# A change to a kernel

A Trainium2 kernel in raw Bass. Each change is traced through the code before it is run; then its result is given, and at the end why.

## The inputs

From the reference program:

~~~python
D_MODEL = 1024
BATCH = 1
SEQ = 1024
DEPTH = 1
DEC_BATCH = 1
DEC_SEQ = 64
PAST_LEN = 128
CHUNK = 64
HEAD_DIM = 64
MIX_WIDTH = D_MODEL
W_A = MIX_WIDTH // 2
W_B = MIX_WIDTH - W_A
H_A = W_A // HEAD_DIM
H_B = W_B // HEAD_DIM
N_PREV_CHUNKS = 8
BAND_CHUNKS = N_PREV_CHUNKS + 1
BAND_PAST = N_PREV_CHUNKS * CHUNK
REL_CLIP = 128
N_REL = 2 * REL_CLIP + 1
Q_BLOCK = 128
N_GROUPS = 4
EXPERTS_PER_GROUP = 8
N_EXPERTS = N_GROUPS * EXPERTS_PER_GROUP
TOP_K_IN_GROUP = 2
D_EXPERT = D_MODEL // 4
IN_COLS = 3 * W_A + H_A + 3 * W_B
SPLITS = (W_A, 2 * W_A, 3 * W_A, 3 * W_A + H_A, 3 * W_A + H_A + W_B, 3 * W_A + H_A + 2 * W_B)
N_MOD = 6
RMS_EPS = 1e-6
ATTN_SCALE = HEAD_DIM ** -0.5
FORGET_BIAS_INIT = 3.0
kernel_name = 'hymba_fox_chunkband_hmoe_stream_step'
~~~

The reference program's inputs, by name, type and shape:

~~~text
x_prompt: float32 [1, 1024, 1024]
x_sample: float32 [1, 64, 1024]
cache_k_a: float32 [1, 1, 128, 8, 64]
cache_v_a: float32 [1, 1, 128, 8, 64]
cache_logf_a: float32 [1, 1, 128, 8]
cache_k_b: float32 [1, 1, 128, 8, 64]
cache_v_b: float32 [1, 1, 128, 8, 64]
c_prompt: float32 [1, 1024]
c_sample: float32 [1, 1024]
w_ada: float32 [1, 1024, 6144]
b_ada: float32 [1, 6144]
norm_mix: float32 [1, 1024]
norm_ffn: float32 [1, 1024]
w_in: float32 [1, 1024, 3080]
b_fgate: float32 [1, 8]
rel_bias: float32 [1, 8, 257]
onorm_a: float32 [1, 512]
onorm_b: float32 [1, 512]
w_out: float32 [1, 1024, 1024]
w_router_group: float32 [1, 1024, 4]
b_router_group: float32 [1, 4]
w_router_expert: float32 [1, 1024, 32]
b_router_expert: float32 [1, 32]
w_gate: float32 [1, 32, 1024, 256]
w_up: float32 [1, 32, 1024, 256]
w_down: float32 [1, 32, 256, 1024]
norm_final: float32 [1024]
~~~

## The kernel

This version passes the check below. Parts that the changes do not touch are left out, as marked.

~~~python
from contextlib import ExitStack
import concourse.bass as bass
from concourse import mybir
F32 = mybir.dt.float32
F32R = mybir.dt.float32r
I32 = mybir.dt.int32
ALU = mybir.AluOpType
ACT = mybir.ActivationFunctionType
AX = mybir.AxisListType
P = 128
D = 1024
NC = D // P
SEQ, DEC, PAST = 1024, 64, 128
NT = SEQ // P
# ... lines 15 to 44 left out
K_ID, K_ONES = 0, P
# ... lines 46 to 81 left out
class Scope:
# ... lines 83 to 85 left out
    def sb(self, name, shape, dt=F32):
        return self.ctx.enter_context(self.nc.sbuf_tensor(f"{self.name}_{name}_sb", shape, dt))
    def ps(self, name, shape, dt=F32):
        return self.ctx.enter_context(self.nc.psum_tensor(f"{self.name}_{name}_ps", shape, dt))
    def sem(self, name):
        self.sems.append(self.ctx.enter_context(self.nc.semaphore(f"{self.name}_{name}_sem")))
# ... lines 92 to 95 left out
    def __call__(self, ins, wait=True):
# ... lines 97 to 100 left out
def build(nc, a, o):
    with ExitStack() as ctx:
# ... lines 103 to 106 left out
        rows_all = keep.sb("rows_all", [P, NT + 1, D])
# ... lines 108 to 110 left out
        k = dict(
            waited=waited,
            consts=consts, vecs=vecs, mod=mod, rows_all=rows_all,
# ... lines 114 to 178 left out
def modulate_in(nc, s, a, o, k, hT, w_split):
# ... lines 180 to 184 left out
    w_ada = [k["rows_all"][:, 4 * j:4 * j + 4, :].rearrange("p t (a n) -> p (t a) n", a=2) for j in range(2)]
    w_ada += [s.sb("w_ada", [P, NC, D // 2])[:, :, :]]
    far = k["rows_all"][:, NT, :].bitcast(I32)
# ... lines 188 to 223 left out
    def _(sp):
# ... lines 225 to 262 left out
    def _(pool):
# ... lines 264 to 279 left out
    def _(act):
# ... lines 281 to 347 left out
    def _(pe):
        ident = consts[:, K_ID:K_ID + P]
# ... lines 350 to 360 left out
        def transpose_x(t):
# ... lines 362 to 366 left out
            for c in range(NC):
                ins = pe.transpose(xT_ps[j][:, c, 0:r], x[0:r, t, c * P:(c + 1) * P], ident[0:r, 0:r])
# ... lines 369 to 418 left out
    def _(dve):
# ... lines 420 to 501 left out
def attention(nc, s, a, o, k, hT, w_parts):
    consts, rows_all, vecs, mod = k["consts"], k["rows_all"], k["vecs"], k["mod"]
    ident = consts[:, K_ID:K_ID + P]
# ... lines 505 to 521 left out
    wo_raw, wo_hi = (rows_all[:, 0:NT, pair_columns(n)] for n in (ALL - 1, ALL - 2))
    gate_rows = rows_all[0:GATE_ROWS, NT, pair_columns(ALL - 1)]
# ... lines 524 to 530 left out
    def late_w(n):
        j = W_HOME[n]
        return rows_all[:, 4 * j:4 * j + 4, :].rearrange("p t (a n) -> p (t a) n", a=2)
# ... lines 534 to 606 left out
    def _(sp):
# ... lines 608 to 639 left out
        def store(n, name, rows, stored):
            sp.wait_ge(pT_out, turn["rows", n, PIECES.index((K if name == "k" else V, 2))] + 1)
            t0 = NT - o["k_b_prompt"].shape[0] // P if banded(n) else 0
            dst = o[f"{name}_{group(n)}_prompt"][:, columns(n)]
            sp.dma_start(dst.rearrange("(t p) n -> p t n", p=P), rows[:, t0:NT, :]).then_inc(stored, 16)
            sp.dma_start(o[f"{name}_{group(n)}_sample"][:, columns(n)], rows[0:DEC, NT, :]).then_inc(stored, 16)
# ... lines 646 to 712 left out
    def _(pool):
# ... lines 714 to 731 left out
        def normalise(n, t0, t1):
# ... lines 733 to 736 left out
            for lo, hi in ((t0, min(t1, NT)), (max(t0, NT), t1)):
                if lo < hi:
                    r = rows_of(lo)
                    heads = rows_all[0:r, lo:hi, pair_columns(n)].rearrange("p t (h n) -> p t h n", n=HD)
# ... lines 741 to 770 left out
    def _(pe):
# ... lines 772 to 789 left out
        def to_rows(n, p):
# ... lines 791 to 795 left out
            for m in range(3):
                r = rows_of(3 * c + m)
                ins = pe.transpose(pT_ps[e % 2][0:r, m, :], exact[:, m * P:m * P + r], ident)
            ins.then_inc(pT_ready, 1)
        def cache_columns(n):
# ... lines 801 to 803 left out
            pe.transpose(pT_ps[e % 2][:, 0, :], cache_k[:, :], ident).then_inc(pT_ready, 1)
        def gate_columns():
# ... lines 806 to 808 left out
            pe.transpose(pT_ps[e % 2][0:GATE_ROWS, 0, :], mod[:, G1:G2 + 1, :, :].rearrange("p s c n -> p (s c n)"), ident)\
              .then_inc(pT_ready, 1)
        def scores(n, at):
            t, r, kb, wide, _ = tile(n, at)
# ... lines 813 to 838 left out
        def transpose(n, at, h):
            t, r, kb, _, u = tile(n, at)
            pe.wait_ge(exp_done, 2 * u + h + 1)
            for quad, (b0, b1) in enumerate(quads(n, at)):
                e = turn["probs", n, at, h, quad]
                pe.wait_ge(pT_out, e - 1)
                for b in range(b0, b1):
                    m = kb[b][1]
                    ins = pe.transpose(pT_ps[e % 2][0:m, b - b0, 0:r], probs[h][0:r, b * P:b * P + m], ident[0:r, 0:r])
                ins.then_inc(pT_ready, 1)
        def values(n, at):
            t, r, kb, _, u = tile(n, at)
# ... lines 851 to 856 left out
            for b, (_, m, vt) in enumerate(kb):
# ... lines 858 to 862 left out
        def back(n, at):
            t, r, _, _, u = tile(n, at)
            pe.wait_ge(oT_out, u + 1)
            pe.transpose(o_ps[0:r, P:2 * P], oT[:, 0:r], ident).then_inc(back_ready, 1)
        def logf_columns():
# ... lines 868 to 870 left out
            for t in range(TILES):
                r = rows_of(t)
                ins = pe.transpose(pT_ps[e % 2][0:r, 0, 8 * t:8 * t + 8], (z[:, t * P:t * P + P] if t < NT else z_end), ident[0:8, 0:8])
# ... lines 874 to 921 left out
    def _(dve):
# ... lines 923 to 980 left out
        def move_pT(n, at, h):
            t, r, kb, _, u = tile(n, at)
# ... lines 983 to 1036 left out
        for n in range(ALL):
            for at in range(TILES):
# ... lines 1039 to 1052 left out
                t, r, _, _, u = tile(n, at)
# ... lines 1054 to 1057 left out
    def _(act):
# ... lines 1059 to 1089 left out
        def columns_out(n, at):
            t, r, _, _, u = tile(n, at)
            act.wait_ge(o_ready, u + 1)
            act.activation(oT[:, 0:r], o_ps[:, 0:r], ACT.Copy).then_inc(oT_out, 1)
        def rows_out(n, at):
            t, r, _, _, u = tile(n, at)
# ... lines 1096 to 1101 left out
            for h in range(2):
                ins = act.activation(rows_all[0:r, t, first + HD * h:first + HD * h + HD],
# ... lines 1104 to 1106 left out
        def head_squares(n, at):
            t, r, _, _, u = tile(n, at)
# ... lines 1109 to 1116 left out
            for h in range(2):
                ins = act.activation(squares[0:r, h, :], rows_all[0:r, t, first + HD * h:first + HD * h + HD], ACT.Square,
# ... lines 1119 to 1163 left out
def mix_out(nc, s, a, o, k):
    consts, rows_all, route = k["consts"], k["rows_all"], k["route"]
    waited = k["waited"]
    ident = consts[:, K_ID:K_ID + P]
# ... lines 1168 to 1172 left out
    earlier = s.sb("earlier", [P, P])
# ... lines 1174 to 1186 left out
    before = s.sb("before", [P, NE])
# ... lines 1188 to 1221 left out
    def _(sp):
# ... lines 1223 to 1246 left out
    def _(pool):
# ... lines 1248 to 1259 left out
        for t in range(TILES):
            r = rows_of(t)
            if not late(t):
                pool.wait_ge(x_ld, 16 * (t + 1))
                pool.wait_ge(y_used, t + 1)
                pool.tensor_tensor(rows_all[0:r, t, :], y[0:r, :], x[0:r, :], ALU.add).then_inc(x1_done, 1)
# ... lines 1266 to 1276 left out
    def _(pe):
        def transpose_o(t):
# ... lines 1279 to 1281 left out
            for c in range(NC):
                ins = pe.transpose(oT_ps[:, c, 0:r], rows_all[0:r, t, c * P:(c + 1) * P], ident[0:r, 0:r])
# ... lines 1284 to 1297 left out
        def transpose_h(t):
# ... lines 1299 to 1302 left out
            for c in range(NC):
                ins = pe.transpose(h2T_ps[:, c, 0:r], h2[0:r, c * P:(c + 1) * P], ident[0:r, 0:r])
            ins.then_inc(h2T_ready, 1)
        def route(t):
            r, (_, g) = rows_of(t), group(t)
# ... lines 1308 to 1352 left out
        for m in range(2):
            lane = slice(BLOCK * m, BLOCK * m + BLOCK)
            pe.matmul(h2T_ps[lane, 0, 0:LOOK], cols[:, m:m + 1].to_broadcast([P, BLOCK]), ident[:, 0:LOOK],
                      start=True, stop=True)
        for m in range(2):
            pe.matmul(y_ps[0:1, m * LOOK:(m + 1) * LOOK], cols[:, 2 + m:3 + m], ident[:, 0:LOOK], start=True, stop=True)
        pe.matmul(y_ps[0:1, T_ROUNDS:T_ROUNDS + 1], cols[:, 4:5], ident[:, 0:1], start=True, stop=True)\
          .then_inc(table_ready, 1)
    @block.scalar
    def _(act):
# ... lines 1363 to 1384 left out
        def square(t):
# ... lines 1386 to 1389 left out
            act.activation(y[0:r, :], rows_all[0:r, t, :], ACT.Square, accum_out=ms[0:r, :]).then_inc(xsq_done, 1)
# ... lines 1391 to 1402 left out
    def _(dve):
# ... lines 1404 to 1408 left out
        def gated(t):
# ... lines 1410 to 1415 left out
            if late(t):
                dve.wait_ge(x_ld, 16 * (t + 1))
                dve.wait_ge(y_used, t + 1)
                dve.tensor_tensor(rows_all[0:r, t, :], y[0:r, :], x[0:r, :], ALU.add).then_inc(x1_done, 1)
# ... lines 1420 to 1423 left out
        def scale_h2(t):
# ... lines 1425 to 1429 left out
            dve.scalar_tensor_tensor(h2[0:r, :], rows_all[0:r, t, :], rstd[0:r, 0:1], a2[0:r, cond_of(t), :],
# ... lines 1431 to 1549 left out
def experts(nc, s, a, o, k):
# ... lines 1551 to 1553 left out
    ident = consts[:, K_ID:K_ID + P]
# ... lines 1555 to 1564 left out
    gu_all_ps = s.ps("gu", [P, 2, 512])
    gu_ps = [gu_all_ps[:, j, :] for j in range(2)]
# ... lines 1567 to 1569 left out
    rows_all = k["rows_all"]
# ... lines 1571 to 1573 left out
    sum_ps = [xT_ps[:, :, :].rearrange("p c n -> p (c n)"), gu_all_ps[:, :, :].rearrange("p c n -> p (c n)"), y_ps[:, :]]
# ... lines 1575 to 1619 left out
    def _(sp):
# ... lines 1621 to 1666 left out
    @block.gpsimd
    def _(pool):
        def listing(p):
            pool.indirect_dma_start(entry[:, p, :], None, k["lists"], bass.IndirectOffsetOnAxis(ap=at[:, p:p + 1], axis=0),
                                    bounds_check=LISTS - 1, oob_is_err=False).then_inc(listed[p % 4], 16)
        def gather(p):
            pool.wait_ge(listed[p % 4], 16 * (p // 4 + 1))
            pool.indirect_dma_start(x[p % 3][:, :], None, k["h2"], bass.IndirectOffsetOnAxis(ap=entry[:, p, 0:1], axis=0),
                                    bounds_check=TOK - 1, oob_is_err=False).then_inc(gathered[p % 3], 16)
        for p in range(3):
            listing(p)
        for j in range(3):
            pool.memset(x[j][:, :], 0.0).then_inc(x_zeroed, 1)
        pool.wait_ge(x_zeroed, 3)
        for p in range(3):
            gather(p)
        for p in range(3, 6):
            listing(p)
        pool.memset(half[:, :], -0.5).then_inc(half_set, 1)
        n = look(pool, T_ROUNDS, 0, 1, ROUNDS)
        def gather_ahead(p):
            pool.wait_ge(xT_ready, p - 2)
            gather(p)
        gather_ahead(3)
        listing(6)
        gather_ahead(4)
        def body(p, n):
            following(pool, p + 5, n, lambda: gather_ahead(p + 5))
            pool.wait_ge(y_out_act, p + 1)
            pool.wait_ge(y_out_dve, p + 1)
            pool.indirect_dma_start(k["yrows"], bass.IndirectOffsetOnAxis(ap=entry[:, p, 1:2], axis=0), y[p % 2][:, :], None,
                                    bounds_check=2 * TOK - 1, oob_is_err=False).then_inc(scattered[p % 2], 16)
            following(pool, p + 7, n, lambda: listing(p + 7))
        in_rounds(pool, n, body)
        pool.wait_ge(half_set, 1)
        for t in range(TILES):
            r = rows_of(t)
            pool.wait_ge(sq_done, t + 1)
            pool.tensor_scalar(ms[0:r, t:t + 1], ms[0:r, t:t + 1], 1.0 / D, EPS, ALU.mult, ALU.add).then_inc(ms_done, 1)
            pool.wait_ge(ms_done, t + 1)
            pool.tensor_tensor(rstd[0:r, t:t + 1], ms[0:r, t:t + 1], half[0:r, :], ALU.pow).then_inc(rstd_done, 1)
    @block.tensor
    def _(pe):
        def transpose_x(p):
            pe.wait_ge(gathered[p % 3], 16 * (p // 3 + 1))
            for c in range(NC):
                ins = pe.transpose(xT_ps[:, c, :], x[p % 3][:, c * P:(c + 1) * P], ident)
            ins.then_inc(xT_ready, 1)
        def gate_up(p):
            slot = look(pe, T_SLOT, p, 0, SLOTS - 1)
            need = look(pe, T_NEED, p, 1, NE)
            alone(pe, loaded, need, waited)
            pe.wait_ge(gu_ld[p % 3], 16 * (p // 3 + 1))
            pe.wait_ge(xT_out_act, p + 1)
            pe.wait_ge(xT_out_dve, p + 1)
            for c in range(NC):
                pe.matmul(gu_ps[p % 2][LANE[0], :], xT[:, c, LANE[0]],
                          a_gu[:, bass.ds(slot, 1), c, :].rearrange("p a n -> p (a n)"),
                          start=(c == 0), stop=(c == NC - 1))
                ins = pe.matmul(gu_ps[p % 2][LANE[1], :], xT[:, c, LANE[1]], b_gu[p % 3][:, c, :],
                                start=(c == 0), stop=(c == NC - 1))
            ins.then_inc(gu_ready, 1)
        def transpose_hidden(p):
            pe.wait_ge(hidden_done, p + 1)
            for c in range(2):
                ins = pe.transpose(hT_ps[:, c * P:(c + 1) * P], gate[:, c * P:(c + 1) * P], ident)
            ins.then_inc(hT_ready, 1)
        def down(p):
            slot = look(pe, T_SLOT, p, 0, SLOTS - 1)
            pe.wait_ge(dn_ld[p % 2], 16 * (p // 2 + 1))
            pe.wait_ge(hT_out, p + 1)
            if p:
                pe.wait_ge(y_out_act, p)
                pe.wait_ge(y_out_dve, p)
            for n in range(2):
                half = slice(512 * n, 512 * n + 512)
                for c in range(2):
                    pe.matmul(y_ps[LANE[0], half], hT[:, c, LANE[0]],
                              a_dn[:, bass.ds(slot, 1), c, half].rearrange("p a n -> p (a n)"),
                              start=(c == 0), stop=(c == 1))
# ... lines 1747 to 1752 stand in the diff
        pe.matmul(y_ps[0:1, 4 * LOOK:4 * LOOK + 1], cols[:, 4:5], ident[:, 0:1], start=True, stop=True)\
          .then_inc(table_ready, 1)
        transpose_x(0)
        pe.wait_ge(table_set, 1)
        gate_up(0)
        transpose_x(1)
        def body(p, n):
            if p % 2 == 0:
                gate_up(p + 1)
                transpose_hidden(p)
                following(pe, p + 2, n, lambda: transpose_x(p + 2))
            elif p + 1 < STEPS:
                if p // 2 + 1 < SURE:
                    gate_up(p + 1)
                    transpose_hidden(p)
                    transpose_x(p + 2)
                else:
                    with pe.If(n > p // 2 + 1):
                        gate_up(p + 1)
                        transpose_hidden(p)
                        transpose_x(p + 2)
                    with pe.Else():
                        transpose_hidden(p)
# ... lines 1776 to 1782 stand in the diff
            if t >= 3:
                pe.wait_ge(gated, t - 2)
            for n in range(0, D, 512):
                pe.matmul(sum_ps[t % 3][0:r, n:n + 512], ident[0:r, 0:r], ya[0:r, t, n:n + 512], start=True, stop=False)
                ins = pe.matmul(sum_ps[t % 3][0:r, n:n + 512], ident[0:r, 0:r], yb[0:r, t, n:n + 512], start=False, stop=True)
            ins.then_inc(summed, 1)
    @block.scalar
    def _(act):
        def expert(p):
            return look(act, T_EXPERT, p, 0, NE - 1)
        def load_gu(p, ex):
            weights(act, ex, b_gu[p % 3][:, :, :], None, gu_ld[p % 3], None)
        def load_dn(p, ex):
            weights(act, ex, None, b_dn[p % 2][:, :, :], None, dn_ld[p % 2])
        def move_xT(p):
            act.wait_ge(xT_ready, p + 1)
            act.activation(xT[:, 0:4, :], xT_ps[:, 0:4, :], ACT.Copy).then_inc(xT_out_act, 1)
        def silu(p):
            act.wait_ge(gu_ready, p + 1)
            if p:
                act.wait_ge(hT_ready, p)
            act.activation(gate[:, :], gu_ps[p % 2][:, 0:DE], ACT.Silu).then_inc(gate_done, 1)
        held = {p: expert(p) for p in (1, 2)}
        load_gu(1, held[1])
        load_dn(1, held[1])
        move_xT(0)
        n = look(act, T_ROUNDS, 0, 1, ROUNDS)
        following(act, 2, n, lambda: load_gu(2, held[2]))
        silu(0)
        move_xT(1)
        def body(p, n):
            following(act, p + 3, n, lambda: load_gu(p + 3, expert(p + 3)))
            following(act, p + 2, n, lambda: move_xT(p + 2))
            if p % 2 == 0:
                silu(p + 1)
            else:
                following(act, p + 1, n, lambda: silu(p + 1))
            act.wait_ge(y_ready, p + 1)
            if p >= 2:
                act.wait_ge(scattered[p % 2], 16 * (p // 2))
            act.activation(y[p % 2][:, 0:512], y_ps[:, 0:512], ACT.Copy, scale=entry[:, p, 2:3].bitcast(F32))\
               .then_inc(y_out_act, 1)
            following(act, p + 2, n, lambda: load_dn(p + 2, expert(p + 2)))
        in_rounds(act, n, body)
        for t in range(TILES):
            r = rows_of(t)
            act.wait_ge(sq_done, t)
            act.wait_ge(x_done, t + 1)
            act.activation(squares[0:r, :], ya[0:r, t, :], ACT.Square, accum_out=ms[0:r, t:t + 1]).then_inc(sq_done, 1)
    @block.vector
    def _(dve):
        own = Own(dve, own_dve)
        blocks = nb[:, :, :].rearrange("p a n -> p (a n)")
        one = consts[:, K_ONES:K_ONES + 2 * NE]
        own(dve.tensor_scalar(some[:, :], blocks, 0.0, None, ALU.is_gt))
        own(dve.tensor_tensor(first[:, :], ended[:, :], blocks, ALU.subtract), wait=False)
        own(dve.tensor_tensor_scan(rank[:, :], one, some[:, :], 0.0, ALU.mult, ALU.add))
        own(dve.scalar_tensor_tensor(first[:, :], first[:, :], steps[:, 0:1], some[:, :], ALU.is_lt, ALU.mult))
        own(dve.tensor_reduce(cols[:, 4:5], first[:, :], AX.X, ALU.add), wait=False)
        own(dve.tensor_tensor(held[:, :], done[:, 0, :], some[:, :], ALU.mult))
        own(dve.tensor_reduce(count[:, :], held[:, :], AX.X, ALU.add))
        own(dve.scalar_tensor_tensor(cols[:, 1:2], count[:, :], 1.0, cols[:, 4:5], ALU.add, ALU.min))
        own(dve.tensor_scalar(count[:, :], cols[:, 1:2], -1.0, None, ALU.add))
        own(dve.tensor_scalar(ahead_i[:, :], count[:, :], 86.0, None, ALU.mult))
        own(dve.tensor_scalar(ahead_i[:, :], ahead_i[:, :], 8, None, ALU.logical_shift_right))
        own(dve.tensor_copy(over[:, :], ahead_i[:, :]))
        own(dve.scalar_tensor_tensor(cols[:, 0:1], over[:, :], -float(SLOTS), count[:, :], ALU.mult, ALU.add))
        own(dve.tensor_scalar(held[:, :], rank[:, :], index, None, ALU.is_le))
        own(dve.tensor_reduce(count[:, :], held[:, :], AX.X, ALU.add))
        own(dve.tensor_scalar(over[:, :], count[:, :], float(NE), -float(NE), ALU.is_ge, ALU.mult))
        own(dve.tensor_tensor(count[:, :], count[:, :], over[:, :], ALU.add))
        own(dve.tensor_scalar(cols[:, 2:3], count[:, :], float(NE - 1), None, ALU.min))
        own(dve.tensor_scalar(held[:, :], rank[:, :], -1.0, index, ALU.add, ALU.is_le))
        own(dve.tensor_tensor(held[:, :], held[:, :], blocks, ALU.mult))
        own(dve.tensor_reduce(count[:, :], held[:, :], AX.X, ALU.add))
        dve.tensor_tensor(cols[:, 3:4], count[:, :], steps[:, :], ALU.min).then_inc(cols_done, 1)
        dve.wait_ge(table_ready, 1)
        dve.tensor_copy(table[:, T_SLOT:T_ROUNDS], y_ps[0:1, 0:4 * LOOK + 1]).then_inc(table_set, 1)
        def move_xT(p):
            dve.wait_ge(xT_ready, p + 1)
# ... lines 1863 to 1883 left out
        def residual(t):
# ... lines 1885 to 1889 left out
            dve.tensor_tensor(out, out, rows_all[0:r, t, :], ALU.add).then_inc(x_done, 1)
# ... lines 1891 to 1981 left out
~~~

## The check

Each version is built for the chip and then run in the instruction-level simulator with its race detector on. The run must end, and the outputs must be finite and agree with the reference within bounds. A version can fail by a data race, a semaphore race, a deadlock, NaN or inf, wrong values, a read of memory that it has not written, or a refusal by the build. The simulator fills memory that was never written with NaN and refuses most reads of bytes that still belong to an earlier tile.

## Change 1, to the kernel above

~~~diff
--- before.py
+++ after.py
@@ -1747,6 +1747,10 @@
                     ins = pe.matmul(y_ps[LANE[1], half], hT[:, c, LANE[1]], b_dn[p % 2][:, c, half],
                                     start=(c == 0), stop=(c == 1))
             ins.then_inc(y_ready, 1)
+        def run_up(m):
+            for _ in range(m):
+                pe.matmul(gu_all_ps[:, 0, :], ident, rows_all[:, 0, 0:512], start=True, stop=True)
+        run_up(3)
         pe.wait_ge(cols_done, 1)
         for m in range(4):
             pe.matmul(y_ps[0:1, m * LOOK:(m + 1) * LOOK], cols[:, m:m + 1], ident[:, 0:LOOK], start=True, stop=True)
@@ -1776,7 +1780,9 @@
             else:
                 transpose_hidden(p)
             down(p)
+        run_up(2)
         in_rounds(pe, look(pe, T_ROUNDS, 0, 1, ROUNDS), body)
+        run_up(12)
         for t in range(TILES):
             r = rows_of(t)
             pe.wait_ge(back[t], 32)
~~~

### Trace

1. The diff, hunk by hunk.
 - Hunk 1 adds `run_up(m)`: m TensorE matmuls into `gu_all_ps[:, 0, :]`, reading `ident` and `rows_all[:, 0, 0:512]`, each with `start=True, stop=True`. No wait or increment is attached. `run_up(3)` is issued before `pe.wait_ge(cols_done, 1)`.
 - Hunk 2 adds `run_up(2)` before `in_rounds(pe, ...)` and `run_up(12)` between the rounds and the final sum loop.

2. Operand legality. `gu_all_ps` is `[P, 2, 512]` in F32, so `[:, 0, :]` is 512 × 4 = 2048 bytes per partition, exactly one bank. The stationary operand `ident` is 128 × 128 and the moving operand is 128 × 512. Both are in SBUF, and `rows_all` has the default F32. K = 128, M = 128 and N = 512 fit a single matmul. No allocation is added.

3. Is `rows_all[:, 0, 0:512]` written on all 128 partitions? In `mix_out`, `rows_all[0:r, t, :]` is written by `pool.tensor_tensor(...)` or by the `late(t)` branch on `dve`; tile 0 is a full prompt tile with r = 128. `residual` here reads `rows_all[0:r, t, :]` and writes `out`. The ordering from `mix_out` into this block rests on the end of the previous block, whose lines are left out; the printed lines show no writer of `rows_all` in `experts`. Nothing printed makes this read a fault.

4. First site, `run_up(3)`. Who else touches gu bank 0 at this point? `silu(0)` waits for `gu_ready` of 1, which only the end of `gate_up(0)` gives. That comes later on the same PE queue. The next writer is `gate_up(0)`, with `start=(c == 0)` on each lane, so the written bits are cleared and the run-up product is overwritten. The Trainium skill's PSUM page states that MATMULs start and complete in program order, so write after write holds. This site is clean.

5. Second site, `run_up(2)`. The PE order by hand is: `transpose_x(0)`, `wait_ge(table_set, 1)`, `gate_up(0)`, `transpose_x(1)`, the definition of `body` (which issues nothing), then `run_up(2)`. For p = 0, `gate_up` writes `gu_ps[0][LANE[0], :]` and `gu_ps[0][LANE[1], :]`, and the last matmul takes `gu_ready` to 1. The list `gu_ps = [gu_all_ps[:, j, :] for j in range(2)]` makes `gu_ps[0]` the very bytes `gu_all_ps[:, 0, :]`.

6. Who reads gu bank 0 after `gu_ready` = 1? ACT does: `act.wait_ge(gu_ready, p + 1)` with p = 0, then `act.activation(gate[:, :], gu_ps[p % 2][:, 0:DE], ACT.Silu)`, which reads columns 0:256 on all partitions. The reader of the up half is in the left-out DVE lines.

7. Does any wait put that read before `run_up(2)`? Between `gate_up(0)` and `run_up(2)`, PE meets only `pe.wait_ge(gathered[p % 3], 16 * (p // 3 + 1))` with p = 1, that is `gathered[1]` ≥ 16. That gather is issued by Pool after `x_zeroed` ≥ 3 and `listed[1]` ≥ 16, neither of which depends on `silu(0)`. The earlier waits on `xT_out_act` and `xT_out_dve` inside `gate_up(0)` concern `xT`. The first PE wait that implies `silu(0)` has finished is `pe.wait_ge(hidden_done, 1)` in `transpose_hidden(0)`, inside `body(0)`, after `run_up(2)`. `silu(0)` likewise waits on nothing that follows `run_up(2)`. The read and the write are unordered both ways.

8. Consequence. TensorE writes the bank that ScalarE reads, which the PSUM page calls a bank collision. If the write lands first, the gate for step 0 is computed from `rows_all` values rather than the expert product, so wrong values would also follow.

9. Inside the rounds, `body(0)` issues `gate_up(1)` into bank 1, so the original alternation separates each write from its reader by a `hidden_done` wait. `run_up(2)` skips that separation.

10. Third site, `run_up(12)`. Each final `body(p)` path reaches `transpose_hidden(p)`, whose `hidden_done` wait follows the use of the last gate and up results. The next user, `sum_ps[1]` (both gu banks), is written by PE with `start=True` at t = 1. This site closes on same-queue order.

11. Weighing. No added wait exists, so no new deadlock or semaphore fault arises. The overwrite of gu bank 0 between `gate_up(0)` and `silu(0)` is unordered on every schedule and met early in the block; wrong values rank behind it. The forecast is a data race on `gu_all_ps[:, 0, :]` between the `run_up(2)` matmuls and the `silu(0)` read.

Verdict before the run: it fails with a data race (chance of passing: 3 in 100).

### Result

The version failed with a data race.

~~~text
PsumBankConflict: PSUM bank conflict (core 0): Activation READ(moe_gu_ps) and the earlier PE WRITE(moe_gu_ps) both use PSUM bank 2, partitions 0-31, and nothing orders them: the earlier instruction is PE instruction #4826 and engine Activation is only synchronized with PE instructions through #4816.
Prior Instruction I-12769 :  PE Matmult out=[dt.float32@moe_gu_ps_set:[[1024, 128], [1, 512]]] in=[dt.float32@keep_rows_all_sb_set:[[9216, 128], [1, 512]], dt.float32@keep_consts_sb_set:[[403, 128], [1, 128]]] start_tensor_calc=True stop_tensor_calc=True tile_size=(128, 128) tile_position=(0, 0) 
Current Instruction I-17814 : ACT Activation wait:S[moe_gu_ready_sem]>=1 out=[dt.float32@moe_gate_sb_set:[[256, 128], [1, 256]]] in=[dt.float32@moe_gu_ps_set:[[1024, 128], [1, 256]], 0, 1, 0] func=ActivationFunctionType.Silu  update:S[moe_gate_done_sem]++1
~~~

## Trying a fix

Steps 5 to 7 found it. PE #4816 ends `gate_up(0)`, the eight transposes of `transpose_x(1)` are likely #4817 to #4824, so #4826 is the second matmul of `run_up(2)`. Activation I-17814 is `silu(0)`. Bank index 1 has no reader before `gate_up(1)`.

~~~diff
--- before.py
+++ after.py
@@ -1750,5 +1750,5 @@
         def run_up(m):
             for _ in range(m):
-                pe.matmul(gu_all_ps[:, 0, :], ident, rows_all[:, 0, 0:512], start=True, stop=True)
+                pe.matmul(gu_all_ps[:, 1, :], ident, rows_all[:, 0, 0:512], start=True, stop=True)
         run_up(3)
         pe.wait_ge(cols_done, 1)
~~~

`run_up(2)` now leaves the `silu(0)` operand alone, and `gate_up(1)` overwrites its product with `start=(c == 0)` in PE order. `run_up(12)` follows the last `hidden_done` wait, which covers either half of `gu_all_ps`. All counts and space stay. The remaining risk is an earlier user of this PSUM bank, or of `rows_all`, that the left-out block end does not order before `run_up(3)`; it is small. Chance of passing: 91 in 100.

The patched version passed the check.

The pass confirms that half 1 of `gu_all_ps` is free at all three `run_up` sites; the patched version was not run on a chip. It is a cure: no wait is added and all 17 matmuls stay, only in the other half. "#4826 is the second matmul" is not settled: if the `gathered[1]` wait takes a number, it is the first. The forecast guessed at the left-out block end before `run_up(3)`.

## Why change 1 failed

Any two engines' accesses to one PSUM bank and quadrant must be ordered; the rule comes from the message and the Trainium skill's PSUM page. Before the change the alternation of `gu_ps[p % 2]` kept this order: the next write to half 0 is `gate_up(2)`, after the `hidden_done` wait. A chip is exposed too: overlap raises `PSUM_COLLISION`, and an early run-up write replaces the gate product (not run).

The trace in hindsight. The forecast of a data race was right. Steps 5 to 7 decided it. Step 7 has one false statement: "The first PE wait that implies `silu(0)` has finished is `pe.wait_ge(hidden_done, 1)`". `body(0)` first calls `gate_up(1)`, which waits for `xT_out_act` ≥ 2; ACT raises that in `move_xT(1)`, queued after `silu(0)` on a strict FIFO engine. That wait also follows `run_up(2)`, so the finding stands. Step 3 left the ordering of `rows_all` to unprinted lines; the patched version still makes that read and passes. It moves `run_up(3)` and `run_up(12)` to half 1 as well, so its pass does not test steps 4 and 10 for half 0. The wrong values of step 8 are not run.

To carry over. When extra matmuls write a PSUM bank that the kernel already uses, list every access by another engine to that bank and quadrant. Check for each that the new matmuls are issued after a wait that implies it has finished, or that it waits, directly or through other waits, until they have finished.
